# A change to a kernel

A Trainium2 kernel in raw Bass. Each change is traced through the code before it is run; then its result is given, and at the end why.

## The inputs

From the reference program:

~~~python
D_MODEL = 1024
BATCH = 1
SEQ = 512
DEPTH = 4
N_MIXERS = 3
EXPAND = 2
D_INNER = EXPAND * D_MODEL
POOL_WINDOWS = (2, 4, 8, 16)
N_POOL_GROUPS = len(POOL_WINDOWS)
POOL_GROUP = D_INNER // N_POOL_GROUPS
CONV_WIDTH = 3
N_HEADS = 16
QK_NOPE_DIM = 128
QK_ROPE_DIM = 64
V_HEAD_DIM = D_INNER // N_HEADS
Q_LORA_RANK = 384
KV_LORA_RANK = 256
MLA_IN_DIM = Q_LORA_RANK + KV_LORA_RANK + QK_ROPE_DIM + D_INNER
ATTN_SCALE = (QK_NOPE_DIM + QK_ROPE_DIM) ** -0.5
ROPE_BASE = 10000.0
Q_BLOCK = 128
NORM_EPS = 1e-6
MAX_POS_OFFSET = 1024
N_POOL = (DEPTH + 2) // 3
N_CONV = (DEPTH + 1) // 3
N_MLA = DEPTH // 3
DEPTH_2 = 1
HEAD_DIM = 64
SWA_HEADS = 4
SWA_KV_HEADS = 2
SWA_WINDOW = 128
SWA_BLOCK = 128
MOBA_HEADS = 4
MOBA_BLOCK = 256
MOBA_TOPK = 3
MOBA_QCHUNK = 64
DN_HEADS = 4
DN_HEAD_DIM = 128
DN_CONV = 4
DN_CHUNK = 64
D_FF = 2816
FFN_CONV = 3
NEG_INF = -1e30
SWA_Q = SWA_HEADS * HEAD_DIM
SWA_KV = SWA_KV_HEADS * HEAD_DIM
MOBA_W = MOBA_HEADS * HEAD_DIM
def setup_inputs(seed=0):
    out = dict(first_inputs(seed))
    for name, value in second_inputs(seed + 1).items():
        if name != "x":
            out[name + "_2"] = value
    return out
def setup_inputs(seed=0):
    import zlib
    import numpy as np
    out = dict(_drawn_inputs(seed))
    spreads = {}
    factors = {'mla_norm': 8.0,
     'mla_q_norm': 8.0,
     'mla_kv_norm': 8.0,
     'swa_sinks_2': 64.0,
     'ffn_conv_b_2': 3.436}
    for name, (base, spread) in spreads.items():
        noise = np.random.default_rng([zlib.crc32(name.encode()), seed]).standard_normal(out[name].shape)
        drawn = base * np.exp(spread * noise) if base else spread * noise
        out[name] = __import__('jax').numpy.asarray(drawn.astype(out[name].dtype))
    for name, factor in factors.items():
        out[name] = (out[name] * factor).astype(out[name].dtype)
    return out
~~~

## The kernel

This version passes the check below. Parts that the changes do not touch are left out, as marked.

~~~python
import concourse.bass as bass
import concourse.mybir as mybir
from contextlib import ExitStack
F32 = mybir.dt.float32
F32R = mybir.dt.float32r
I32 = mybir.dt.int32
ALU = mybir.AluOpType
ACT = mybir.ActivationFunctionType
AX = mybir.AxisListType
P = 128
S = 512
D = 1024
DI = 2048
DT = D // P
# ... lines 15 to 34 left out
BANKS = 4
# ... lines 36 to 93 left out
        self.made = 0
# ... lines 95 to 104 left out
CHUNKS = S // CHUNK
PAIRS = 2 * CHUNKS
# ... lines 107 to 113 left out
def mixer_steps():
# ... lines 115 to 128 left out
    act += each("nw") + [("avc", 0), ("avc", 1), ("ex", 0), ("oc", 0), ("avc", 2), ("avc", 3), ("ex", 1)]
# ... lines 130 to 133 left out
    def valued(k):
        if k >= 0:
            pe.append(("pv", k))
            act.append(("mc", k))
    for c in range(1, CHUNKS):
        a, b = 2 * c, 2 * c + 1
        pe += [("s", a), ("nv", c), ("s", b)]
        act += [("ex", a)]
# ... lines 142 to 145 left out
        act += [("ex", b)]
# ... lines 147 to 151 left out
    turned(PAIRS - 2)
    pe += [("ns", 2)]
    act += [("nr", 0), ("nr", 1), ("nl", 2)]
    valued(PAIRS - 3)
    act += [("nr", 2)]
    turned(PAIRS - 1)
    pe += [("ns", 3)]
    act += [("nl", 3)]
    valued(PAIRS - 2)
    act += [("nr", 3)]
    valued(PAIRS - 1)
    dve += [("rs", PAIRS - 1), "scaled"] + each("on")
# ... lines 164 to 184 left out
def program(nc, x_in, stream, params_in, consts_in, consts2_in, pos_in, out, phases):
    ctx = ExitStack()
    with ctx:
        def sb(name, shape, dt=F32, on=ctx):
            return on.enter_context(nc.sbuf_tensor(name, shape, dt))
        def sem(name):
            return ctx.enter_context(nc.semaphore(name))
# ... lines 192 to 281 left out
        mixed = sb("mixed", [P, DT, S], F32, over)
        kb, decay = mixed[:, 0:4, :], mixed[:, 4:8, :]
# ... lines 284 to 318 left out
        proj = ctx.enter_context(nc.psum_tensor("proj", [P, BANKS, S], F32))
        aux = ctx.enter_context(nc.psum_tensor("aux", [P, 4, S], F32))
# ... lines 321 to 333 left out
        stat_done = sem("stat_done")
        both_done = sem("both_done")
        std_done = sem("std_done")
        log_done = sem("log_done")
        prod_done = sem("prod_done")
        ah_done = sem("ah_done")
        al_done = sem("al_done")
        silu_done = sem("silu_done")
        gate_done = sem("gate_done")
        tap_done = sem("tap_done")
        x_done = sem("x_done")
        y_scaled, residual_made, residual_copied = sem("y_scaled"), sem("residual_made"), sem("residual_copied")
        pos_loaded = sem("pos_loaded")
        angle_done = sem("angle_done")
        cs_done = sem("cs_done")
        norm_done = sem("norm_done")
        lat_done = sem("lat_done")
        mul_done = sem("mul_done")
        lath_done = sem("lath_done")
        extra_done = sem("extra_done")
        scores_done = sem("scores_done")
        bias_done = sem("bias_done")
        exp_done = sem("exp_done")
        probs_done = sem("probs_done")
        turned = sem("turned")
        pt_done = sem("pt_done")
        pv_done = sem("pv_done")
        og_done = sem("og_done")
        up_done = sem("up_done")
        up_taken = sem("up_taken")
        v_taken = sem("v_taken")
        sums_done = sem("sums_done")
        probs2_done = sem("probs2_done")
        k_rope_in = sem("k_rope_in")
        k_rot_done = sem("k_rot_done")
        k_rope_hi, k_rope_lo = sem("k_rope_hi"), sem("k_rope_lo")
        q_rope_hi, q_rope_lo = sem("q_rope_hi"), sem("q_rope_lo")
        ready = sem("ready")
        dve_step = sem("dve_step")
        consts2_loaded = sem("consts2_loaded")
        conv_done = sem("conv_done")
        heads_in = sem("heads_in")
        pair_scaled = sem("pair_scaled")
        gated = sem("gated")
        x_scaled = sem("x_scaled")
        mix_pe, mix_dve, mix_act = sem("mix_pe"), sem("mix_dve"), sem("mix_act")
        PE_STEP, DVE_STEP, ACT_STEP = (Steps(names) for names in mixer_steps())
        def banks(i):
            return proj[:, i, :] if i < BANKS else aux[:, i - BANKS, :]
        def blocks_of(ap):
            return ap.rearrange("p (b k) -> p b k", k=P)
        def level(l):
            return consts2[:, l * CHUNK:l * CHUNK + CHUNK].unsqueeze(1).broadcast_to([P, 4, CHUNK])
        def head_bank(h, i):
            return (aux if i == 0 else proj)[:, h, :]
        def compact(ap):
            return ap[:, 0:4 * CHUNK].rearrange("p (b k) -> p b k", k=CHUNK)
        def decay_of(h):
            return compact(decay[:, h, :])
        def lower_of(h):
            return compact(kb[:, h, :])
        def within_of(h):
            return compact(kf[:, h, :])
        def pair_of(k):
            tl, qb = k // 4, k % 4
            first = max(qb - 1, 0) if tl < 2 else 0
# ... lines 400 to 405 stand in the diff
            return aux[:, 0, :] if blk % 2 else proj[:, SPARE_BANK, :]
        def update_bank(h):
            return proj[:, 2 + h, :] if h < 2 else aux[:, h - 2, :]
        def pair_heads(tl):
            return (tl, tl + 2) if tl < 2 else (2 * tl - 4, 2 * tl - 3)
        def bias_of(k, head):
            w = pair_of(k)[3]
            return bias_a[:, head, 2 * P - w:] if k < 8 else bias_b[:, head, 4 * P - w:]
        block = ctx.enter_context(nc.Block())
        def par(name, f):
            at = f + PARAMS[name]
            return params[:, bass.ds(at, 1)]
        def con(name, n=1, at=0):
            return consts[:, CONSTS[name] + at:CONSTS[name] + at + n]
        def split_after(n):
            return n + 1 < len(phases)
        def two_norms(n):
            return phases[n + 1] == "mixer"
        def up_bank(j):
            return proj[:, 2 + j % 2, :]
        def up_ready(eng, j, first):
            _, ends, held = UP_TILES[j]
            if ends is not None:
                eng.wait_ge(slot_free, first + ends + RING)
            else:
                eng.wait_ge(up_done, held)
        def up_free(eng, j):
            if j >= 2:
                before = [kind for kind, _, _ in UP_TILES[:j - 1]]
                of_v = before.count("v")
                if before[-1] == "v":
                    eng.wait_ge(v_taken, of_v)
                else:
                    eng.wait_ge(up_taken, len(before) - of_v)
        def score_banks(qb, w):
            return aux[:, 2 * (qb % 2):2 * (qb % 2) + 2, 0:w]
        def stat(kind, qb):
            at = 4 * kind + 2 * (qb % 2)
            return small[:, at:at + 2]
        MAXIMUM, BIAS, SUM, INVERSE = range(4)
        attention_unit = n_units(phases[:phases.index("mla")]) - RING + 2 * 22 if "mla" in phases else 0
        units = n_units(phases)
        assert units % RING in (0, 2)
        @block.sync
        def _(sp):
            sp.dma_start(x[:, 0, :], x_in[:, 0, :]).then_inc(x_loaded[0], 16)
            def load(i, pair):
                sp.wait_ge(stage_free, i * RING + (2 * pair + 2))
                sp.dma_start(w_stage[:, 2 * pair:2 * pair + 2, :], stream[i * 2 + pair, :, :].rearrange("p (u n) -> p u n", u=2)).then_inc(loaded[pair], 16)
            load(0, 0)
            load(0, 1)
            for h in (2, 3):
                sp.dma_start(x[:, 2 * h:2 * h + 2, :], x_in[:, 2 * h:2 * h + 2, :]).then_inc(x_loaded[h + 1], 16)
            with sp.Fori(1, units // RING) as i:
                load(i, 0)
                load(i, 1)
            if units % RING:
                load(units // RING, 0)
            if phases[-1] == "ffn":
                done = x_updates(phases)
                for first, last, copied, summed in STORES:
                    if copied:
                        sp.wait_ge(residual_copied, copied)
                    if summed:
                        sp.wait_ge(x_done, DT * (done - 1) + summed)
                    sp.dma_start(out[:, first:last, :], x[:, first:last, :]).then_inc(stored, 16)
# ... lines 472 to 477 left out
        def _(pool):
# ... lines 479 to 512 left out
            for k in range(PAIRS - 1):
# ... lines 514 to 519 left out
                if k % 4 == 3 or k == PAIRS - 2:
                    blk = min(k // 4, 3)
                    pool.wait_ge(mix_act, ACT_STEP["osq", blk])
                    pool.tensor_tensor(mixed[:, 4:8, blk * P:blk * P + P], mixed[:, 4:8, blk * P:blk * P + P],
# ... lines 524 to 526 left out
        def _(pe):
# ... lines 528 to 530 left out
            def products(bank, blocks, rhs, first_wait=None, hold=False):
                if bank is None:
                    o = aux[:, 0, :]
                else:
                    o = proj[:, bank, :]
                    pe.wait_ge(taken, tile.now(1))
                for b in range(blocks):
# ... lines 538 to 542 left out
                    cols = slice(b % 4 * P, b % 4 * P + P)
# ... lines 544 to 582 left out
            def stats_with_last_square():
                squares.up(DT)
                pe.wait_ge(ssum_done, squares.n - 1)
                pe.matmul(aux[:, 0, :], ones[:, :], ssum[:, :], start=True, stop=False).then_inc(ssum_done, 1)
                pe.wait_ge(sq_done, squares.n)
                pe.matmul(aux[:, 0, :], ones[:, :], sq[:, (squares.n - 1) % 2, :], start=False, stop=True).then_inc(stat_done, 1)
            def residual_sums():
                def residual(j):
                    if j >= 3:
                        pe.wait_ge(residual_copied, j - 2)
                    pe.matmul(aux[:, 1 + j % 3, :], con("ident", P), x[:, RESIDUAL_ON_PE[j], :], start=True, stop=False)
                for j in range(3):
                    residual(j)
                for j, f in enumerate(RESIDUAL_ON_PE):
# ... lines 597 to 599 left out
                    pe.matmul(aux[:, 1 + j % 3, :], con("ident", P), y[:, f, :], start=False, stop=True).then_inc(residual_made, 1)
            def stats():
                if two_sums[0]:
                    pe.wait_ge(both_done, 1)
                    pe.matmul(aux[:, 1, :], ones[:, :], ssum_gain[:, :], start=True, stop=True).then_inc(stat_done, 1)
                    squares.up(DT)
                pe.wait_ge(ssum_done, squares.up(DT))
                pe.matmul(aux[:, 0, :], ones[:, :], ssum[:, :], start=True, stop=True).then_inc(stat_done, 1)
            def latent_attention():
# ... lines 609 to 613 left out
                pe.matmul(aux[:, 0, :], ones[:, :], ssum[:, :], start=True, stop=True).then_inc(stat_done, 1)
                pe.wait_ge(norm_done, 2)
                pe.matmul(aux[:, 1, :], ones[:, :], sum_kv[:, :], start=True, stop=True).then_inc(stat_done, 1)
# ... lines 617 to 620 left out
                pe.matmul(aux[:, 2, :], con("swap", P), q_sin[:, :], start=True, stop=True).then_inc(extra_done, 1)
# ... lines 622 to 625 left out
                def up(stationary_blocks, latent, at=0):
# ... lines 627 to 633 left out
                    for b in range(stationary_blocks):
                        cols, k = slice((at + b) * P, (at + b + 1) * P), latent + b
# ... lines 636 to 651 left out
                def v_up(blk, last):
# ... lines 653 to 655 left out
                    o, toks = up_bank(j), slice(blk * P, blk * P + P)
# ... lines 657 to 667 left out
                def scores(p, qb):
# ... lines 669 to 674 left out
                    q = slice(qb * P, w)
# ... lines 676 to 681 left out
                def turn(p, qb):
                    for h in (1, 0):
                        pe.wait_ge(probs2_done if h else probs_done, 4 * p + qb + 1)
                        for kb in range(qb + 1):
                            keys = slice(kb * P, kb * P + P)
                            mm = pe.transpose(score_banks(qb, S)[:, h, keys], pr[:, qb % 2, h, keys], con("ident", P))
                    mm.then_inc(turned, 1)
                def values(p, qb):
# ... lines 690 to 696 left out
                    for h in range(2):
                        of_head = slice((2 * (p % 2) + h) * P, (2 * (p % 2) + h) * P + P)
                        for kb in range(qb + 1):
                            mm = pe.matmul(proj[:, h, qb * P:qb * P + P], v_heads[:, p // 2 % 2, kb, of_head],
                                           pt[:, qb % 2, h, kb * P:kb * P + P], start=(kb == 0), stop=(kb == qb))
                    mm.then_inc(pv_done, 1)
                def out_blocks(first, n):
                    o, slot = proj[:, tile.n % BANKS, :], unit.n % RING
                    for b in range(first, first + n):
# ... lines 706 to 709 left out
                        cols = slice(b % 4 * P, b % 4 * P + P)
# ... lines 711 to 772 left out
            def made(ins, name):
                ins.then_inc(mix_pe, 1)
                PE_STEP.next(name)
# ... lines 776 to 802 left out
            def delta_products():
# ... lines 804 to 807 left out
                for h in HEADS:
                    pe.wait_ge(heads_in, 12 + 2 * (h + 1))
                    pe.wait_ge(mix_act, ACT_STEP["sk", h])
# ... lines 811 to 813 left out
                pe.wait_ge(mix_act, ACT_STEP["sq", 3])
# ... lines 815 to 833 left out
                tiles(1)
                for h in HEADS:
                    pe.wait_ge(mix_act, ACT_STEP["edt", h])
                    made(per_block(h, 0, None, lambda blk: vf[:, h, blk * P:blk * P + P], turn=True), ("vt", h))
                tiles(1)
                for h in HEADS:
                    pe.wait_ge(mix_act, ACT_STEP["vb", h])
                    made(per_block(h, 0, None, lambda blk: kf[:, h, blk * P:blk * P + P], turn=True), ("kt", h))
                tiles(1)
                for h in HEADS:
                    pe.wait_ge(mix_act, ACT_STEP["kd", h])
                    made(per_chunk(h, 0, tokens_of(kf, h), tokens_of(kb, h)), ("g1", h))
                tiles(1)
                for h in HEADS:
                    pe.wait_ge(mix_dve, DVE_STEP["lt", h])
                    made(per_chunk(h, 0, tokens_of(kf, h), tokens_of(qf, h)), ("g2", h))
                tiles(1)
            def inverse():
                for h in HEADS:
                    pe.wait_ge(mix_dve, DVE_STEP["at", h])
                    made(per_chunk(h, 0, chunk_of(xt, h), ident_of), ("x1", h))
                pe.wait_ge(taken, tile.now() + BANKS)
                for h in HEADS:
                    made(spread_row(h, 1, 32 + h), ("bg2", h))
                for l in range(1, LEVELS):
                    for h in HEADS:
                        if l == 1:
                            pe.wait_ge(mix_act, ACT_STEP["xc", h])
                            pe.wait_ge(mix_dve, DVE_STEP["qd", h])
                        else:
                            pe.wait_ge(mix_dve, DVE_STEP[f"xt{l - 1}", h])
                        made(per_chunk(h, 1, chunk_of(e_mat, h), chunk_of(x_mat, h)), (f"y{l}", h))
                    for h in HEADS:
                        pe.wait_ge(mix_act, ACT_STEP[f"yc{l}", h])
                        mm = per_chunk(h, 0, chunk_of(y_mat, h), chunk_of(xt, h))
                        if l < LEVELS - 1:
                            mm = per_chunk(h, 1, chunk_of(xt, h), chunk_of(y_mat, h))
                        made(mm, (f"p{l}", h))
                attend(0)
                for half in range(2):
                    for first in (0, 2):
                        pair = ((first, CHUNK * half), (first + 1, CHUNK - CHUNK * half))
                        for h, r in pair:
                            if half:
                                pe.wait_ge(mix_pe, PE_STEP["wh", first + 1])
                            else:
                                pe.wait_ge(mix_dve, DVE_STEP[f"xt{LEVELS - 1}", h])
                        for blk in range(4):
                            for h, r in pair:
                                mm = pe.matmul(head_bank(h, 0)[:, blk * P + r:blk * P + r + CHUNK],
                                               blocks_of(vf[:, h, :])[r:r + CHUNK, blk, :], xt[r:r + CHUNK, h, blk, :],
                                               start=True, stop=True)
                                if blk == 3:
                                    made(mm, ("wt" if half else "wh", h))
                for h in HEADS:
                    if h >= 2:
                        pe.wait_ge(mix_act, ACT_STEP["nw", h - 2])
                    for blk in range(4):
                        for r in (0, CHUNK):
                            mm = pe.matmul(update_bank(h)[r:r + CHUNK, blk * P:blk * P + P], xt[r:r + CHUNK, h, blk, :],
                                           vbeta[r:r + CHUNK, h, blk, :], start=True, stop=True)
                    made(mm, ("u", h))
            def attend(k):
                _, qb, first, w = pair_of(k)
                tl = k // 4
                if k == 1:
                    pe.wait_ge(mix_dve, DVE_STEP["uc", 1])
                if k >= 2:
                    pe.wait_ge(mix_act, ACT_STEP["ex", k - 2])
                for t in range(2):
                    part = slice(64 * t, 64 * t + 64)
                    q, keys = (a_q[part, tl, :], a_kv[part, 0, :]) if tl < 2 else (b_q[part, tl - 2, :], b_k[part, tl - 2, :])
                    mm = pe.matmul(pair_scores(k)[:, t, :], q[:, qb * P:qb * P + P], keys[:, first:first + w],
                                   start=True, stop=True)
                made(mm, ("s", k))
            def new_values(c):
                r = CHUNK * (c % 2)
                toks = slice(c * CHUNK, c * CHUNK + CHUNK)
                pe.wait_ge(mix_dve, DVE_STEP["st", c - 1])
                for h in HEADS:
                    mm = pe.matmul(aux[r:r + CHUNK, 0, h * P:h * P + P], vf[:, h, toks], state[:, h, :],
                                   start=(h == 0), stop=True, skip_group_check=True)
                made(mm, ("nv", c))
            def output_and_update(c, last_value):
                blk, r = c // 2, CHUNK * (c % 2)
                toks = slice(c * CHUNK, c * CHUNK + CHUNK)
                if c:
                    pe.wait_ge(mix_act, ACT_STEP["oc", c - 1] if last_value < 0 else
                               max(ACT_STEP["oc", c - 1], ACT_STEP["mc", last_value]))
                    for h in HEADS:
                        pe.matmul(aux[:, 1, h * CHUNK:h * CHUNK + CHUNK], state[:, h, :], qf[:, h, toks],
                                  start=(h == 0), stop=False, skip_group_check=True)
                    pe.wait_ge(mix_dve, DVE_STEP["vn", c])
                else:
                    pe.wait_ge(mix_dve, DVE_STEP["uc", 3])
                def values_of(h):
                    return vnew[r:r + CHUNK, h * P:h * P + P] if c else vbeta[0:CHUNK, h, 0, :]
                for h in HEADS:
                    mm = pe.matmul(aux[:, 1, h * CHUNK:h * CHUNK + CHUNK], values_of(h), within_of(h)[r:r + CHUNK, blk, :],
                                   start=(c == 0 and h == 0), stop=True, skip_group_check=True)
                made(mm, ("o", c))
                if c < CHUNKS - 1:
                    for h in HEADS:
                        mm = pe.matmul(aux[:, 0, h * P:h * P + P], kdec[r:r + CHUNK, h, blk, :], values_of(h),
                                       start=(h == 0), stop=True, skip_group_check=True)
                    made(mm, ("su", c))
            def turn_values_in(blk):
                if blk < 2:
                    pe.wait_ge(mix_act, ACT_STEP["nw", 2 + blk])
                else:
                    pe.wait_ge(mix_act, ACT_STEP["avc", blk - 2])
                for i, v in enumerate((a_kv[:, 1, :], b_v[:, 0, :], b_v[:, 1, :])):
                    mm = pe.transpose(aux[:, 2 + blk % 2, i * P:i * P + P], v[:, blk * P:blk * P + P], con("ident", P))
                made(mm, ("av", blk))
            def turn(k):
                w = pair_of(k)[3]
                pe.wait_ge(mix_act, ACT_STEP["pc", k - 1] if k else ACT_STEP["avc", 3])
                if k < PAIRS - 1:
                    pe.wait_ge(pair_scaled, k + 1)
                else:
                    pe.wait_ge(mix_dve, DVE_STEP["scaled"])
                for t in range(2):
                    for kb_ in range(w // P):
                        mm = pe.transpose(aux[:, 2 + t, kb_ * P:kb_ * P + P],
                                          probs[:, k % 3, t, kb_ * P:kb_ * P + P], con("ident", P))
                made(mm, ("t", k))
            def values(k, outputs_read):
                if k < 0:
# ... lines 962 to 973 stand in the diff
                made(mm, ("pv", k))
            def output_sums(blk):
                pe.wait_ge(mix_act, ACT_STEP["osq", blk] if blk < 2 else max(ACT_STEP["osq", blk], ACT_STEP["nl", blk - 2]))
                made(pe.matmul(norm_bank(blk), ones[:, :], squares_of(blk), start=True, stop=True), ("ns", blk))
            def hybrid_mixer():
                project_in(14)
                delta_products()
                inverse()
                attend(1)
                turn_values_in(0)
                turn_values_in(1)
                output_and_update(0, -1)
                turn_values_in(2)
                turn_values_in(3)
                for c in range(1, CHUNKS):
                    a, b = 2 * c, 2 * c + 1
                    attend(a)
                    new_values(c)
                    attend(b)
                    turn(a - 2)
                    output_and_update(c, a - 4)
                    values(a - 3, c)
                    turn(b - 2)
                    values(b - 3, c)
                pe.wait_ge(mix_act, ACT_STEP["ex", PAIRS - 2])
                pe.wait_ge(mix_dve, DVE_STEP["vn", CHUNKS - 1])
                output_sums(0)
                output_sums(1)
                pe.wait_ge(mix_act, ACT_STEP["ex", PAIRS - 1])
                assert (tile.n + TOGETHER) % BANKS == SPARE_BANK
                pe.wait_ge(taken, tile.now(TOGETHER))
                out_products(0)
                turn(PAIRS - 2)
                output_sums(2)
                out_products(1)
                values(PAIRS - 3, CHUNKS - 1)
                turn(PAIRS - 1)
                output_sums(3)
                values(PAIRS - 2, CHUNKS - 1)
                out_products(2)
                values(PAIRS - 1, CHUNKS - 1)
                for k in range(EARLY_OUT, DT):
                    out_products(k)
                tile.up(TOGETHER)
                pe.wait_ge(mix_act, ACT_STEP["nl", 2])
                for t in range(DT - TOGETHER):
                    products(tile.n % BANKS, DT, of_mixed)
                al.up(DT)
            def out_products(k):
                pe.wait_ge(al_done, al.n + k + 1)
                hi, lo = of_mixed(k)
                for t in range(TOGETHER):
                    b = k * TOGETHER + t
                    if b % 4 == 0:
                        pe.wait_ge(stage_free, unit.now(1 + RING))
                    o, slot, cols = proj[:, (tile.n + t) % BANKS, :], unit.n % RING, slice(b % 4 * P, b % 4 * P + P)
                    pe.matmul(o, w_hi[:, slot, cols], hi, start=(k == 0), stop=False)
                    pe.matmul(o, w_hi[:, slot, cols], lo, start=False, stop=False)
                    mm = pe.matmul(o, w_lo[:, slot, cols], hi, start=False, stop=(k == DT - 1))
                    if b % 4 == 3:
                        mm.then_inc(slot_free, 1)
                        unit.up()
            def together(tiles_of, first_wait, ks):
                pe.wait_ge(taken, tile.now(TOGETHER))
                for k in range(ks):
                    first_wait(k)
                    hi, lo = tiles_of(k)
                    for t in range(TOGETHER):
                        b = k * TOGETHER + t
                        if b % 4 == 0:
                            pe.wait_ge(stage_free, unit.now(1 + RING))
                        o, slot, cols = proj[:, (tile.n + t) % BANKS, :], unit.n % RING, slice(b % 4 * P, b % 4 * P + P)
                        pe.matmul(o, w_hi[:, slot, cols], hi, start=(k == 0), stop=False)
                        pe.matmul(o, w_hi[:, slot, cols], lo, start=False, stop=False)
                        mm = pe.matmul(o, w_lo[:, slot, cols], hi, start=False, stop=(k == ks - 1))
                        if b % 4 == 3:
                            mm.then_inc(slot_free, 1)
                            unit.up()
                tile.up(TOGETHER)
            pe.wait_ge(stage_free, RING)
            if phases[0] == "final":
                stats()
            for n, ph in enumerate(phases):
                if ph.startswith("pool"):
                    project_in(IT)
                    with Rolled(pe, 4, {unit: 12, tile: 8}) as g:
                        for t in range(4):
                            products(tile.n % BANKS, 8, of_x)
                        for t in range(4):
                            products(tile.n % BANKS, 4, lambda c: (act_h[:, g * 4 + (4 + c), :], act_l[:, g * 4 + (4 + c), :]),
                                     (lambda c: pe.wait_ge(al_done, al.n + IT)) if t == 0 else None)
                    project_out(IT, 4, al.n + IT)
                    al.up(2 * IT)
# ... lines 1067 to 1088 left out
        def _(act):
# ... lines 1090 to 1092 left out
            def his(n):
                for _ in range(n):
# ... lines 1095 to 1101 left out
                    act.activation(w_hi[:, u % RING, :], w_stage[:, u % RING, :], ACT.Copy).then_inc(hi_done, 1)
# ... lines 1103 to 1118 left out
            def deviation(ahead, twice=False):
                if ahead:
                    his(4)
                if twice:
                    stds.up()
                    act.wait_ge(stat_done, stds.n)
                    act.activation(std[:, :], aux[:, 1, :], ACT.Ln, bias=con("eps2"), scale=1.0 / D).then_inc(log_done, 1)
# ... lines 1126 to 1128 left out
                    act.activation(r_final[:, :], aux[:, 0, :], ACT.Ln, bias=con("eps"), scale=1.0 / D).then_inc(log_done, 1)
# ... lines 1130 to 1136 left out
                act.activation(std[:, :], aux[:, 0, :], ACT.Ln, bias=con("eps"), scale=1.0 / D).then_inc(log_done, 1)
# ... lines 1138 to 1147 left out
            def grouped_out_tiles_of_y():
                for t in range(DT):
# ... lines 1150 to 1152 left out
                    square(proj[:, tile.n % BANKS, :])
# ... lines 1154 to 1156 left out
            def out_tiles_of_y(per_tile):
                act.preload_act_table_set(LOG_AND_EXP)
                with Rolled(act, DT // 4, {unit: 4 * per_tile, tile: 4, sqs: 4}):
                    for t in range(4):
                        his(per_tile - 1)
                        act.wait_ge(slot_free, unit.now(1))
                        square(proj[:, tile.n % BANKS, :])
# ... lines 1164 to 1174 left out
            def operand(slot, wait, value):
                act.wait_ge(wait, value)
                act.activation(act_h[:, slot, :], prod[:, :], ACT.Copy).then_inc(ah_done, 1)
            def latent_attention():
# ... lines 1179 to 1185 left out
                for bank, n, to in ((0, 384, std), (1, 256, std_kv)):
                    stds.up()
                    act.wait_ge(stat_done, stds.n)
                    act.activation(to[:, :], aux[:, bank, :], ACT.Sqrt, bias=con("eps"), scale=1.0 / n).then_inc(std_done, 1)
# ... lines 1190 to 1197 left out
                for t in range(IT):
# ... lines 1199 to 1207 left out
                    if t == 14:
                        act.wait_ge(k_rot_done, 1)
                        act.activation(k_rope_h[:, :], k_rot[:, :], ACT.Copy).then_inc(k_rope_hi, 1)
                assert unit.n == attention_unit + 4
                v_tiles = iter([j for j, (kind, _, _) in enumerate(UP_TILES) if kind == "v"])
                def take_v(quad, blk):
                    j = next(v_tiles)
                    up_ready(act, j, attention_unit)
                    act.activation(v_heads[:, quad % 2, blk, :], up_bank(j), ACT.Copy).then_inc(v_taken, 1)
# ... lines 1217 to 1225 left out
                def copy_turned(p, qb):
# ... lines 1227 to 1230 left out
                    act.activation(pt[:, qb % 2, :, 0:w], score_banks(qb, w), ACT.Copy).then_inc(pt_done, 1)
                def rope_hi(p):
                    act.wait_ge(up_taken, 6 * p + 5)
                    for h in range(2):
                        half = slice(64 * h, 64 * h + 64)
                        act.activation(q_rope[half, h, :], qr[half, p % 2, :], ACT.Copy).then_inc(q_rope_hi, 1)
                def heads_hi(p):
                    for h in range(2):
                        act.wait_ge(og_done, 2 * p + h + 1)
                        act.activation(act_h[:, 2 * p + h, :], og[:, h, :], ACT.Copy).then_inc(ah_done, 1)
# ... lines 1241 to 1274 left out
            def hybrid_mixer():
                act.dma_start(consts2[:, :], consts2_in).then_inc(consts2_loaded, 16)
                ins, convs = Count(), Count()
                def made(i, name):
                    i.then_inc(mix_act, 1)
                    act.wait_ge(mix_act, ACT_STEP.next(name))
                made(act.activation(nega[32:36, :], params[32:36, PARAMS["a_log"]:PARAMS["a_log"] + 1], ACT.Exp), "nega")
                made(act.activation(nega[32:36, :], nega[32:36, :], ACT.Copy, scale=-1.0), "minus")
# ... lines 1283 to 1290 left out
                def front_tile(i):
# ... lines 1292 to 1295 left out
                    elif kind == "v":
                        conv_tile(vf[:, h, :])
                    elif kind == "k":
                        conv_tile(kf[:, h, :], squares8[:, h, :])
                    elif kind == "q":
# ... lines 1301 to 1339 left out
                his_of(1)
                for h in HEADS:
                    act.wait_ge(mix_pe, PE_STEP["vt", h])
                    for blk in range(4):
                        ins = act.activation(vbeta[:, h, blk, :], head_bank(h, 0)[:, blk * P:blk * P + P], ACT.Copy,
                                             scale=cols[:, blk, h:h + 1])
                    made(ins, ("vb", h))
                his_of(1)
                for h in HEADS:
                    act.wait_ge(mix_dve, DVE_STEP["kbe", h])
                    for blk in range(4):
                        ins = act.activation(kdec[:, h, blk, :], head_bank(h, 0)[:, blk * P:blk * P + P], ACT.Copy,
                                             scale=ckd[:, blk, h:h + 1])
                    made(ins, ("kd", h))
                his_of(3)
                for h in HEADS:
                    act.wait_ge(mix_pe, PE_STEP["x1", h])
                    made(act.activation(x_mat[:, h, :, :], compact(head_bank(h, 0)), ACT.Copy), ("xc", h))
                for h in HEADS:
                    act.wait_ge(mix_pe, PE_STEP["bg2", h])
                    made(act.activation(egl[:, h, :], head_bank(h, 1)[:, CHUNK - 1::CHUNK], ACT.Exp), ("egl", h))
                    made(act.activation(eg[:, h, :, :], blocks_of(head_bank(h, 1)), ACT.Exp), ("eg", h))
                for l in range(1, LEVELS):
                    for h in HEADS:
                        act.wait_ge(mix_pe, PE_STEP[f"y{l}", h])
                        made(act.activation(y_mat[:, h, :, :], compact(head_bank(h, 1)), ACT.Copy), (f"yc{l}", h))
                    if l == 1:
                        act.wait_ge(consts2_loaded, 16)
                        act.wait_ge(mix_dve, DVE_STEP["e1", 3])
                    for i in range(2 * l - 2, 2 * l) if l <= BIASES // 2 else ():
                        if i < 4:
                            to, dist, slope = bias_a[:, i, :], consts2[:, CONSTS2["dist_swa"]:CONSTS2["dist_swa"] + 2 * P], SLOPES_SWA[i]
                        else:
                            to, dist, slope = bias_b[:, i - 4, :], consts2[:, CONSTS2["dist"]:CONSTS2["dist"] + 4 * P], SLOPES_MOBA[i - 4]
                        made(act.activation(to, dist, ACT.Copy, scale=-slope), ("fill", i))
                for h in HEADS:
                    act.wait_ge(mix_pe, PE_STEP["wt", h])
                    made(act.activation(vf[:, h, :], head_bank(h, 0), ACT.Copy, scale=-1.0), ("nw", h))
                def values_in(blk):
                    act.wait_ge(mix_pe, PE_STEP["av", blk])
                    made(act.activation(v_tok[:, blk, :, :], blocks_of(aux[:, 2 + blk % 2, 0:3 * P]), ACT.Copy), ("avc", blk))
                def exponentials(k):
                    tl, w = k // 4, pair_of(k)[3]
                    act.wait_ge(mix_dve, DVE_STEP["mx", k])
                    if k >= 2:
                        act.wait_ge(pair_scaled, k - 1)
                    for t in range(2):
                        e = act.activation(probs[:, k % 3, t, 0:w], pair_scores(k)[:, t, :], ACT.Exp, scale=-1.0,
                                           bias=soft[:, k % 2, 0, t:t + 1], accum_out=soft[:, k % 2, 1, t:t + 1])
                    if tl < 2:
                        for t in range(2):
                            sink = PARAMS["sinks"] + 2 * tl + t
                            e = act.activation(soft[:, k % 2, 2, t:t + 1], params[:, sink:sink + 1], ACT.Exp,
                                               bias=soft[:, k % 2, 0, t:t + 1])
                    made(e, ("ex", k))
                def turned(k):
                    w = pair_of(k)[3]
                    act.wait_ge(mix_pe, PE_STEP["t", k])
                    made(act.activation(probs_t[:, k % 2, :, 0:w], aux[:, 2:4, 0:w], ACT.Copy), ("pc", k))
                def outputs_in(c):
                    act.wait_ge(mix_pe, PE_STEP["o", c])
                    made(act.activation(mixed[:, 4:8, c * CHUNK:c * CHUNK + CHUNK],
                                        aux[:, 1, 0:4 * CHUNK].rearrange("p (h k) -> p h k", k=CHUNK), ACT.Copy), ("oc", c))
                def valued(k):
                    if k < 0:
# ... lines 1405 to 1411 stand in the diff
                    act.activation(act_h[:, k, :], mixed[:, k, :], ACT.Copy).then_inc(ah_done, 1)
                values_in(0)
                values_in(1)
                exponentials(0)
                outputs_in(0)
                values_in(2)
                values_in(3)
                exponentials(1)
                for c in range(1, CHUNKS):
                    a, b = 2 * c, 2 * c + 1
                    exponentials(a)
                    turned(a - 2)
                    outputs_in(c)
                    if c % 2:
                        toks = slice(c // 2 * P, c // 2 * P + P)
                        made(act.activation(squares_of(c // 2), mixed[:, 4:8, toks], ACT.Square), ("osq", c // 2))
                    valued(a - 3)
                    exponentials(b)
                    turned(b - 2)
                    valued(b - 3)
                def norm_log(blk):
                    act.wait_ge(mix_pe, PE_STEP["ns", blk])
                    made(act.activation(squares_of(blk), blocks_of(norm_bank(blk)), ACT.Ln, bias=con("eps"), scale=1.0 / P), ("nl", blk))
                def norm_root(blk):
                    made(act.activation(squares_of(blk), squares_of(blk), ACT.Exp, scale=-0.5), ("nr", blk))
                norm_log(0)
                norm_log(1)
                turned(PAIRS - 2)
                norm_root(0)
                norm_root(1)
                norm_log(2)
                valued(PAIRS - 3)
                norm_root(2)
                turned(PAIRS - 1)
                norm_log(3)
                valued(PAIRS - 2)
                norm_root(3)
                valued(PAIRS - 1)
                act.wait_ge(mix_dve, DVE_STEP["on", 3])
                for k in range(4, DT):
                    hi_of_mixed(k)
                hi_of_mixed(3)
            act.dma_start(params[:, 0:DT], params_in[:, 0:DT]).then_inc(norm_loaded, 16)
            act.dma_start(x[:, 1, :], x_in[:, 1, :]).then_inc(x_loaded[1], 16)
            act.dma_start(x[:, 2:4, :], x_in[:, 2:4, :]).then_inc(x_loaded[2], 16)
            act.wait_ge(stage_free, RING)
            act.preload_act_table_set(LOG_AND_EXP)
            act.wait_ge(norm_loaded, 16)
            for f in range(DT):
                act.wait_ge(x_loaded[f if f < 2 else f // 2 + 1], 16)
                operand_hi(f, NORM_OF[phases[0]])
                if f < 4:
                    his(1)
                if f == 4:
                    act.dma_start(params[:, DT:], params_in[:, DT:]).then_inc(consts_loaded, 16)
                    act.dma_start(consts[:, :], consts_in).then_inc(consts_loaded, 16)
            for f in range(DT):
                square(x[:, f, :])
                if f % 2:
                    his(1)
            act.wait_ge(consts_loaded, 32)
            deviation(False)
            for n, ph in enumerate(phases):
                nxt = NORM_OF[phases[n + 1]] if split_after(n) else None
                ahead = split_after(n) and phases[n + 1] in GROUPED
                twice = split_after(n) and two_norms(n)
# ... lines 1478 to 1515 left out
                if ph == "ffn":
# ... lines 1517 to 1535 left out
                    for j, f in enumerate(RESIDUAL_ON_PE):
                        act.wait_ge(residual_made, j + 1)
                        act.activation(x[:, f, :], aux[:, 1 + j % 3, :], ACT.Copy).then_inc(residual_copied, 1)
        @block.vector
        def _(dve):
# ... lines 1541 to 1545 left out
            def bank(n_units):
                unit.up(n_units)
                dve.wait_ge(slot_free, unit.now() + RING)
                return proj[:, tile.n % BANKS, :]
# ... lines 1550 to 1655 left out
            def latent_attention():
# ... lines 1657 to 1682 left out
                for t in range(IT):
# ... lines 1684 to 1691 left out
                    if t == 13:
                        dve.wait_ge(extra_done, 1)
                        dve.tensor_tensor(k_rot[:, :], k_rot[:, :], aux[:, 2, :], ALU.add).then_inc(k_rot_done, 1)
# ... lines 1695 to 1716 left out
                def rope_lo(p):
                    dve.wait_ge(q_rope_hi, 2 * p + 2)
                    for h in range(2):
                        mine, other = slice(64 * h, 64 * h + 64), slice(64 - 64 * h, 128 - 64 * h)
# ... lines 1721 to 1740 left out
                def gated_heads(p):
                    dve.wait_ge(pv_done, 4 * p + 4)
                    for h in range(2):
                        dve.tensor_tensor(og[:, h, :], proj[:, h, :], zs[:, 2 * p + h, :], ALU.mult).then_inc(og_done, 1)
# ... lines 1745 to 1790 left out
            def hybrid_mixer():
# ... lines 1792 to 1807 left out
                def made(ins, name):
                    ins.then_inc(mix_dve, 1)
                    dve.wait_ge(mix_dve, DVE_STEP.next(name))
# ... lines 1811 to 1813 left out
                for name in FRONT:
# ... lines 1815 to 1821 left out
                    elif name[0] == "z":
# ... lines 1823 to 1838 left out
                def normed(to, h, lengths, name, step):
                    dve.wait_ge(mix_act, ACT_STEP[step, h])
# ... lines 1841 to 1849 left out
                dve.wait_ge(mix_act, ACT_STEP["tanh"])
# ... lines 1851 to 1853 left out
                dve.wait_ge(mix_act, ACT_STEP["ln"])
# ... lines 1855 to 1868 left out
                dve.wait_ge(mix_act, ACT_STEP["cexp"])
# ... lines 1870 to 1908 left out
                for h in HEADS:
                    dve.wait_ge(mix_act, ACT_STEP["eg", h])
# ... lines 1911 to 1924 left out
                def scale_of(k):
                    sums = soft[:, k % 2, 1, :]
                    dve.wait_ge(mix_act, ACT_STEP["ex", k])
# ... lines 1928 to 1930 left out
                def maxima(k):
                    tl, w = k // 4, pair_of(k)[3]
                    dve.wait_ge(mix_pe, PE_STEP["s", k])
                    for t, head in enumerate(pair_heads(tl)):
                        scores = pair_scores(k)[:, t, :]
                        ins = dve.tensor_tensor_reduce(scores, scores, bias_of(k, head), -1.0,
                                                       less_sinks[:, 2 * tl + t:2 * tl + t + 1] if tl < 2 else 3e38,
                                                       ALU.add, ALU.min, soft[:, k % 2, 0, t:t + 1])
                    made(ins, ("mx", k))
                def lo_of_mixed(k):
                    als.up()
                    dve.wait_ge(ah_done, als.now())
                    dve.tensor_tensor(act_l[:, k, :], mixed[:, k, :], act_h[:, k, :].bitcast(F32),
                                      ALU.subtract).then_inc(al_done, 1)
                dve.wait_ge(mix_act, ACT_STEP["fill", BIASES - 1])
                def update_state(c):
                    dve.wait_ge(mix_pe, PE_STEP["su", c])
                    for h in HEADS:
                        if c:
                            ins = dve.scalar_tensor_tensor(state[:, h, :], state[:, h, :], egl[:, h, c:c + 1],
                                                           aux[:, 0, h * P:h * P + P], ALU.mult, ALU.add)
                        else:
                            ins = dve.tensor_copy(state[:, h, :], aux[:, 0, h * P:h * P + P])
# ... lines 1954 to 1961 left out
                for c in range(1, CHUNKS):
# ... lines 1963 to 1966 left out
                    made(dve.tensor_tensor(blocks_of(vnew[r:r + CHUNK, :]), blocks_of(aux[r:r + CHUNK, 0, :]),
# ... lines 1968 to 1975 left out
                scale_of(PAIRS - 1)
                for t in range(2):
                    ins = dve.tensor_scalar(probs[:, (PAIRS - 1) % 3, t, :], probs[:, (PAIRS - 1) % 3, t, :],
                                            soft[:, (PAIRS - 1) % 2, 1, t:t + 1], None, ALU.mult)
                made(ins, "scaled")
                lo_of_mixed(2)
                for blk in range(4):
                    toks = slice(blk * P, blk * P + P)
                    dve.wait_ge(mix_act, ACT_STEP["nr", blk])
                    dve.wait_ge(gated, blk + 1)
                    made(dve.scalar_tensor_tensor(mixed[:, 4:8, toks], mixed[:, 4:8, toks], par("dn_norm", 0), squares_of(blk),
# ... lines 1987 to 2086 left out
def weight_blocks(a, phase):
# ... lines 2088 to 2142 left out
    if phase == "mixer":
# ... lines 2144 to 2148 left out
        for name in FRONT:
            if name == "ba":
                tile(ba, 0)
            elif name[0] == "z":
# ... lines 2153 to 2243 left out
~~~

## The check

Each version is built for the chip and then run in the instruction-level simulator with its race detector on. The run must end, and the outputs must be finite and agree with the reference within bounds. A version can fail by a data race, a semaphore race, a deadlock, NaN or inf, wrong values, a read of memory that it has not written, or a refusal by the build. The simulator fills memory that was never written with NaN and refuses most reads of bytes that still belong to an earlier tile.

## Change 1, to the kernel above

~~~diff
--- before.py
+++ after.py
@@ -400,6 +400,8 @@
             return tl, qb, first * P, (qb + 1 - first) * P
         def pair_scores(k):
             return proj[:, 2 * (k % 2):2 * (k % 2) + 2, 0:pair_of(k)[3]]
+        def values_at(k):
+            return slice((2 + k % 2) * P, (3 + k % 2) * P)
         def squares_of(blk):
             return osq[:, blk, :, :] if blk < 2 else blocks_of(cy[:, blk - 2, :])
         def norm_bank(blk):
@@ -962,12 +964,12 @@
                     return
                 tl, qb, first, w = pair_of(k)
                 pe.wait_ge(mix_act, max(ACT_STEP["pc", k], ACT_STEP["oc", outputs_read]))
-                if k:
-                    pe.wait_ge(mix_act, ACT_STEP["mc", k - 1])
+                if k > 1:
+                    pe.wait_ge(mix_act, ACT_STEP["mc", k - 2])
                 for kb_ in range(w // P):
                     for t, head in enumerate(pair_heads(tl)):
                         at = 64 * t if tl < 2 else P + 64 * head
-                        mm = pe.matmul(aux[64 * t:64 * t + 64, 1, 2 * P:3 * P],
+                        mm = pe.matmul(aux[64 * t:64 * t + 64, 1, values_at(k)],
                                        v_tok[:, first // P + kb_, at // P, at % P:at % P + 64],
                                        probs_t[:, k % 2, t, kb_ * P:kb_ * P + P],
                                        start=(kb_ == 0), stop=(kb_ == w // P - 1), skip_group_check=True)
@@ -1405,7 +1407,7 @@
                         return
                     tl, qb = k // 4, k % 4
                     act.wait_ge(mix_pe, PE_STEP["pv", k])
-                    made(act.activation(mixed[:, tl, qb * P:qb * P + P], aux[:, 1, 2 * P:3 * P], ACT.Copy), ("mc", k))
+                    made(act.activation(mixed[:, tl, qb * P:qb * P + P], aux[:, 1, values_at(k)], ACT.Copy), ("mc", k))
                     if qb == 3 and tl < 3:
                         hi_of_mixed(tl)
                 def hi_of_mixed(k):
~~~

### Trace

1. The hunks, in order.
   - Hunk 1 adds `values_at(k)`: columns 256:384 for even k, 384:512 for odd k.
   - Hunk 2, in PE `values(k, outputs_read)`: the wait on `ACT_STEP["mc", k - 1]` (for k at least 1) becomes `ACT_STEP["mc", k - 2]` (for k at least 2). The output moves from `aux[.., 1, 2 * P:3 * P]` to `aux[.., 1, values_at(k)]`.
   - Hunk 3, in ACT `valued(k)`: the copy into `mixed` reads `aux[:, 1, values_at(k)]`. The semaphores stay `mix_act` and `mix_pe`.

2. Shapes and bounds. `(2 + k % 2) * P` is 256 or 384, and the ends are 384 or 512. With F32 one `S` row is 512 words, 2 KiB, so both slots sit in one bank, aux bank 1. The writer and the reader use the same function of k, so names and widths (128) agree.

3. Who else uses columns 384:512 of that bank? `output_and_update` writes `aux[:, 1, h * CHUNK:...]`, 4 × 64 = 256 columns, 0:256. `update_bank(3)` is aux bank 1 in full, read as ("uc", 3), and chunk 0 waits `DVE_STEP["uc", 3]` before it writes the bank. `norm_bank` uses aux bank 0 or the spare proj bank, and `turn` uses aux banks 2 and 3. The new columns are free in the loop.

4. Accumulation bits. Does `start=True` of k spoil another open group? The Trainium skill says that a starting matmul clears the bits, not the data, of the whole bank in the quadrants it writes. Values k, the next "o" and values k+1 are issued one after another on PE, each group finished before the next starts. The two t halves write partitions 0:64 and 64:128, separate quadrants. Finished data from k-1 survives.

5. Slot reuse. Values k overwrites the slot of k-2, and the wait `ACT_STEP["mc", k - 2]` covers that copy. For k = 0 and 1 no earlier copy uses the slot. `probs_t[:, k % 2]` is still covered by the wait on "pc" k. No same-address race remains.

6. Now the bank itself. May PE write columns of slot k while ACT still copies slot k-1? The skill's PSUM page says that a TensorE write and a ScalarE read in the same bank and quadrant collide even at disjoint columns, and that the hardware does not arbitrate. So an order between the copy "mc" k-1 and the matmuls of k is needed from some other wait.

7. Run c = 1: a = 2, b = 3. Only `values(0, 1)` is real; it waits "pc" 0 and "oc" 1. No earlier "mc" exists.

8. Run c = 2: a = 4, b = 5. ACT's order is ex 4, pc 2, oc 2, mc 1, ex 5, pc 3, mc 2. PE's order is s 4, nv 2, s 5, t 2, o 2, su 2, `values(1, 2)`, t 3, `values(2, 2)`.
   - `values(1, 2)` waits for oc 2. ACT's `made` waits each step in turn, and mc 0 came in c = 1, so that copy is over.
   - `values(2, 2)` waits max(pc 2, oc 2), then mc 0. All three precede mc 1 in ACT's order.

9. Does t 3, which stands between the two, close it? `turn(3)` waits `ACT_STEP["pc", 2]` and `pair_scaled` at 4. The first precedes mc 1, and scaling pair 3 rests on ex 3, from the previous iteration. Neither reaches mc 1. After pv 1, ACT copies bank 1 columns 384:512 while PE may transpose into aux 2 and 3 and then write bank 1 columns 256:384, on all four quadrants. The elapsed time of the transposes is not an order.

10. The kept waits elsewhere: `output_and_update` waits `max(ACT_STEP["oc", c - 1], ACT_STEP["mc", last_value])`, with last_value = a - 4 = 0 at c = 2, so "o" does not meet a copy. `values` waits "oc" too, although columns 0:256 are disjoint from its own. Those keep the whole bank exclusive; only mc k-1 lost its guard.

11. The tail: `values(14, 7)` waits pc 14, oc 7 and mc 12. ACT's order is pc 14, nr 0, nr 1, nl 2, mc 13, so mc 13 is open. `turn(15)` before it waits pc 14 and "scaled", and `output_sums(3)` waits osq 3 and nl 1, all ahead of mc 13. `values(15)` waits pc 15, which follows mc 13 but precedes mc 14: open again.

12. Deadlock: the change only weakens a wait to an earlier step, so it adds no cycle.

13. Weighing: addresses, bits and data stay right, and nothing hangs. The finding is the unordered pair mc k-1 (ScalarE read) and pv k (TensorE write) in aux bank 1, first at k = 2. The forecast is a PSUM bank conflict reported by the race check; a pass is possible only if the two are judged by columns alone.

Verdict before the run: it fails with a data race (chance of passing: 12 in 100).

### Result

The version failed with a data race.

~~~text
PsumBankConflict: PSUM bank conflict (core 0): Activation READ(aux) and the earlier PE WRITE(aux) both use PSUM bank 5, partitions 0-31, and nothing orders them: the earlier instruction is PE instruction #7860 and engine Activation is only synchronized with PE instructions through #7853.
Prior Instruction I-6143 :  PE Matmult out=[dt.float32@aux_set+768:[[2048, 64], [1, 128]]] in=[dt.float32@probs_t_set+128:[[2048, 128], [1, 128]], dt.float32@v_tok_set+768:[[1536, 128], [1, 64]]] start_tensor_calc=False stop_tensor_calc=True tile_size=(128, 64) tile_position=(0, 0) 
Current Instruction I-10018 : ACT Activation wait:S[mix_pe]>=116 out=[dt.float32@mixed_set+128:[[4096, 128], [1, 128]]] in=[dt.float32@aux_set+896:[[2048, 128], [1, 128]], 0, 1, 0] func=ActivationFunctionType.Copy  update:S[mix_act]++1
~~~

## Why change 1 failed

Another version passed the same check. Against the failing version:

~~~diff
--- before.py
+++ after.py
@@ -400,8 +400,10 @@
             return tl, qb, first * P, (qb + 1 - first) * P
         def pair_scores(k):
             return proj[:, 2 * (k % 2):2 * (k % 2) + 2, 0:pair_of(k)[3]]
-        def values_at(k):
-            return slice((2 + k % 2) * P, (3 + k % 2) * P)
+        def among_scores(k):
+            return k % 2 == 1 and k <= PAIRS - 5
+        def values_bank(k):
+            return proj[:, 0, 0:P] if among_scores(k) else aux[:, 1, 2 * P:3 * P]
         def squares_of(blk):
             return osq[:, blk, :, :] if blk < 2 else blocks_of(cy[:, blk - 2, :])
         def norm_bank(blk):
@@ -902,6 +904,8 @@
                     pe.wait_ge(mix_dve, DVE_STEP["uc", 1])
                 if k >= 2:
                     pe.wait_ge(mix_act, ACT_STEP["ex", k - 2])
+                if k % 2 == 0 and k >= 6:
+                    pe.wait_ge(mix_act, ACT_STEP["mc", k - 5])
                 for t in range(2):
                     part = slice(64 * t, 64 * t + 64)
                     q, keys = (a_q[part, tl, :], a_kv[part, 0, :]) if tl < 2 else (b_q[part, tl - 2, :], b_k[part, tl - 2, :])
@@ -964,12 +968,14 @@
                     return
                 tl, qb, first, w = pair_of(k)
                 pe.wait_ge(mix_act, max(ACT_STEP["pc", k], ACT_STEP["oc", outputs_read]))
-                if k > 1:
-                    pe.wait_ge(mix_act, ACT_STEP["mc", k - 2])
+                if among_scores(k):
+                    pe.wait_ge(mix_act, ACT_STEP["ex", k + 3])
+                elif k:
+                    pe.wait_ge(mix_act, ACT_STEP["mc", k - 2 if among_scores(k - 1) else k - 1])
                 for kb_ in range(w // P):
                     for t, head in enumerate(pair_heads(tl)):
                         at = 64 * t if tl < 2 else P + 64 * head
-                        mm = pe.matmul(aux[64 * t:64 * t + 64, 1, values_at(k)],
+                        mm = pe.matmul(values_bank(k)[64 * t:64 * t + 64, :],
                                        v_tok[:, first // P + kb_, at // P, at % P:at % P + 64],
                                        probs_t[:, k % 2, t, kb_ * P:kb_ * P + P],
                                        start=(kb_ == 0), stop=(kb_ == w // P - 1), skip_group_check=True)
@@ -997,7 +1003,7 @@
                     values(a - 3, c)
                     turn(b - 2)
                     values(b - 3, c)
-                pe.wait_ge(mix_act, ACT_STEP["ex", PAIRS - 2])
+                pe.wait_ge(mix_act, max(ACT_STEP["ex", PAIRS - 2], ACT_STEP["mc", PAIRS - 5]))
                 pe.wait_ge(mix_dve, DVE_STEP["vn", CHUNKS - 1])
                 output_sums(0)
                 output_sums(1)
@@ -1407,7 +1413,7 @@
                         return
                     tl, qb = k // 4, k % 4
                     act.wait_ge(mix_pe, PE_STEP["pv", k])
-                    made(act.activation(mixed[:, tl, qb * P:qb * P + P], aux[:, 1, values_at(k)], ACT.Copy), ("mc", k))
+                    made(act.activation(mixed[:, tl, qb * P:qb * P + P], values_bank(k), ACT.Copy), ("mc", k))
                     if qb == 3 and tl < 3:
                         hi_of_mixed(tl)
                 def hi_of_mixed(k):
~~~

Change 1 moves odd pairs to columns 384:512 and weakens the wait to `ACT_STEP["mc", k - 2]`. Both slots stay in `aux[:, 1, ...]`, which is bank 5 (4 proj banks, then aux 1).

The message names pair 2 against pair 1. `mixed_set+128` and `aux_set+896` (512 + 384) are the copy mc 1. `aux_set+768` with `v_tok_set+768` (block 2) and `probs_t_set+128` is values(2) at kb_ = 1, t = 0. PE finishes pv 1, issues four transposes for t 3 (w = 256), then values(2); its wait on mc 0 precedes mc 1. If pv 1 ends at #7853, its third matmul is #7860, as printed. ACT waits only for `mix_pe` 116, likely pv 1.

The rule is the skill page's, and the message agrees: a TensorE write and a ScalarE read of one bank and quadrant need an order, disjoint columns included. The page measures error 1004 and wrong reads, so a chip is exposed; not run here. The earlier kernel's wait on mc k-1 ordered the pair.

The repair cures it. `values_bank` puts odd k up to 11 in proj bank 0 after `ACT_STEP["ex", k + 3]`. `attend` waits mc k-5 and the tail mc 11 before that bank is reused. Other k wait for the last copy from aux bank 1.

The trace in hindsight. The forecast was right and so was its cause. Steps 6, 8 and 9 decided it: the bank and quadrant rule, then ACT's order against PE's at k = 2, the pair that the message names. 

Step 9's "scaling pair 3 rests on ex 3" leans on left-out Pool lines; the result agrees with it, since nothing ordered the pair. Step 11's tail pairs, 13 against 14 and 14 against 15, are not shown by this run, which stopped earlier; the code supports them. The passing version does not have them: k = 14 and k = 15 again wait for mc k-1. Step 13's doubt, that columns alone might be judged, is settled: the checker judges by bank and partitions.

To carry over. When a PSUM region is double-buffered and its wait is loosened by one trip, check that the two slots lie in different banks or quadrants, because disjoint columns of one bank still need an order between TensorE and the engine that reads.
